# A change to a kernel

A Trainium2 kernel in raw Bass. Each change is traced through the code before it is run; then its result is given, and at the end why.

## The inputs

From the reference program:

~~~python
D_MODEL = 1024
BATCH = 1
SEQ = 512
DEPTH = 1
POOL_WINDOWS = (2, 4, 8, 16)
POOL_GROUPS = len(POOL_WINDOWS)
POOL_GROUP_DIM = D_MODEL // 16
POOL_WIDTH = POOL_GROUPS * POOL_GROUP_DIM
ATTN_PATTERNS = ((128, 1), (512, 4), (2048, 16))
N_ATTN_GROUPS = len(ATTN_PATTERNS)
HEAD_DIM = 64
HEADS_PER_GROUP = 4
N_ATTN_HEADS = N_ATTN_GROUPS * HEADS_PER_GROUP
ATTN_WIDTH = N_ATTN_HEADS * HEAD_DIM
ATTN_OUT_WIDTH = HEADS_PER_GROUP * HEAD_DIM
ROPE_THETA = 10000.0
BLOCK = 128
N_BRANCHES = 2
IN_WIDTH = POOL_WIDTH + 3 * ATTN_WIDTH + N_BRANCHES * D_MODEL
D_FF = ((8 * D_MODEL // 3 + 255) // 256) * 256
N_MOD = 9
EPS = 1e-6
DEPTH_2 = 2
N_MIXERS = 2
N_CONV_LAYERS = (DEPTH_2 + N_MIXERS - 1) // N_MIXERS
N_ATTN_LAYERS = DEPTH_2 // N_MIXERS
CONV_WIDTH = 3
N_HEADS = 16
KV_LATENT = 128
N_IDX_HEADS = 8
IDX_DIM = 64
TOPK_MAX = 256
Q_BLOCK = 128
ATTN_IN_WIDTH = N_HEADS * KV_LATENT + KV_LATENT + N_IDX_HEADS * IDX_DIM + IDX_DIM + N_IDX_HEADS
N_BUCKETS = 32
def setup_inputs(seed=0):
    out = dict(first_inputs(seed))
    for name, value in second_inputs(seed + 1).items():
        if name != "x":
            out[name + "_2"] = value
    return out
def setup_inputs(seed=0):
    import zlib
    import numpy as np
    out = dict(_drawn_inputs(seed))
    spreads = {}
    factors = {'g_norm_ffn1': 4.297,
     'g_norm_mix': 4.205,
     'pool_scale': 2.729,
     'g_norm_ffn2': 4.483,
     'kv_norm_g_2': 8.0,
     'kidx_ln_g_2': 8.0,
     'kidx_ln_b_2': 8.0,
     'router_bg_2': 6.78,
     'router_be_2': 8.0}
    for name, (base, spread) in spreads.items():
        noise = np.random.default_rng([zlib.crc32(name.encode()), seed]).standard_normal(out[name].shape)
        drawn = base * np.exp(spread * noise) if base else spread * noise
        out[name] = __import__('jax').numpy.asarray(drawn.astype(out[name].dtype))
    for name, factor in factors.items():
        out[name] = (out[name] * factor).astype(out[name].dtype)
    return out
~~~

## The kernel

This version passes the check below. Parts that the changes do not touch are left out, as marked.

~~~python
from contextlib import ExitStack
import numpy as np
import concourse.bass as bass
from concourse import mybir
F32 = mybir.dt.float32
I32 = mybir.dt.int32
U32 = mybir.dt.uint32
F32R = mybir.dt.float32r
ALU = mybir.AluOpType
ACT = mybir.ActivationFunctionType
AXX = mybir.AxisListType.X
P = 128
SEQ = 512
D = 1024
KT = D // P
TT = SEQ // P
FF = 2816
FT = FF // P
# ... lines 19 to 29 left out
IDX_DIM = 64
# ... lines 31 to 40 left out
QUAD = 4
# ... lines 42 to 44 left out
CHUNK = 2048
# ... lines 46 to 60 left out
CC = {}
# ... lines 62 to 88 left out
        for half in range(2):
# ... lines 90 to 102 left out
        self.eng, self.sem, self.n = eng, sem, 0
# ... lines 104 to 108 left out
def build(nc, A, out):
    with ExitStack() as ctx:
# ... lines 111 to 113 left out
        def sem(name):
            if name not in _sems:
                _sems[name] = ctx.enter_context(nc.semaphore(name))
            return _sems[name]
        H = sb("H", [P, KT, SEQ])
        HT = H[:].rearrange("p k s -> p (k s)").rearrange("p (t d) -> p t d", t=TT)
        with nc.sbuf_tensor("U", [P, KT, SEQ], F32) as U:
# ... lines 121 to 127 left out
        mod = sb("mod", [P, 72])
        gains = sb("gains", [P, 24])
        gates = sb("gates", [P, 24])
# ... lines 131 to 136 left out
        ones = sb("ones", [P, P])
        epsc = sb("epsc", [P, 3])
        plan_ = sb("plan", [P, 4])
        diag = sb("diag", [P, TT, P])
        small = sb("small", [P, 64])
# ... lines 142 to 148 left out
        with nc.sbuf_tensor("arena", [P, 28544], F32) as arena, nc.sbuf_tensor("ring", [P, RING, CHUNK], F32) as ring:
# ... lines 150 to 152 left out
        bank = [ctx.enter_context(nc.psum_tensor(f"bank{i}", [P, 512], F32)) for i in range(8)]
        ident = keep[:, CC["ident"]:CC["ident"] + P]
        causal = keep[:, CC["causal"]:CC["causal"] + P]
        before = keep[:, CC["before"]:CC["before"] + P]
# ... lines 157 to 173 left out
        def col(name, i=0):
            return par[:, PC[name] + i:PC[name] + i + 1]
        spread = nc.dram_tensor("bias_spread", [P, HEADS2, 640], F32, kind="Internal").ap()
# ... lines 177 to 183 left out
        UP = (rounded(12288, KT, SEQ), rounded(16384, KT, SEQ))
# ... lines 185 to 188 left out
        UM = (ring_low[:, 4:6].rearrange("p r c -> p (r c)").rearrange("p (k s) -> p k s", k=KT),
              SEL[:].rearrange("p t d -> p (t d)").rearrange("p (k s) -> p k s", k=KT))
# ... lines 191 to 283 left out
        def out_slot(name, q):
            return 4 * ((q + (name == "dsa_out")) % 2)
        def turned_banks(j, t):
# ... lines 287 to 300 stand in the diff
            return H_AT[i] + 4 + 4 * th + d + 1
        def sum_bank(t, h):
# ... lines 303 to 408 left out
                    held[0], held[1], held[4], held[5] = [("mix_tile", MIX + v) for v in (14, 16, 16, 16)]
# ... lines 410 to 416 left out
        splits, split_at = [], {}
        for name, which, ns in [
# ... lines 419 to 426 left out
                ("conv_out", "a", range(first["conv_out"], first["conv_out"] + 4)),
                ("dsa_qi", "b", range(1, 3)),
                ("dsa_q", "b", range(3, 11)),
                ("dsa_out", "b", range(first["dsa_out"], first["dsa_out"] + 8))]:
# ... lines 431 to 437 stand in the diff
            n_ += m
        def high(i):
# ... lines 440 to 463 left out
                return ("mix_tile", MIX) if g else None
# ... lines 465 to 472 left out
                return ("t_low", tiles_at["ffn1_out"] + FT + 12)
# ... lines 474 to 488 left out
        OUTS = ("ffn0_out", "mix_out", "ffn1_out", "conv_out", "dsa_out")
# ... lines 490 to 537 left out
                sp.wait_ge(sem("t_low"), tiles_at[name] + (2 * HEADS2 if layer else KT))
# ... lines 539 to 544 left out
                sp.wait_ge(sem(name + "_used"), 8 if layer else 4)
# ... lines 546 to 587 left out
        def _(pool):
# ... lines 589 to 609 left out
            pool.wait_ge(sem("ffn0_out_used"), 12)
# ... lines 611 to 645 left out
            for layer in range(2):
# ... lines 647 to 658 left out
                else:
# ... lines 660 to 669 left out
                    shifted = bass.AP(spread.tensor, P - 1, [[HEADS2 * 640 - 1, P], [640, HEADS2], [1, SEQ]])
# ... lines 671 to 690 left out
        def _(act):
# ... lines 692 to 703 left out
            def weights_high(i, j=None, more=0):
                which, n = splits[i]
                landed(act, which, n, more)
                if i >= WBUF and high_free(i):
                    s, v = high_free(i)
                    act.wait_ge(sem(s), v if j is None else j)
                buf, nk, cols = high(i)
                A_(buf, ring[:, slots[which][n], 0:nk * cols], ACT.Copy).then_inc(sem("w_high"), 1)
            def tile_high(dst, src):
                A_(dst, src, ACT.Copy).then_inc(sem("t_high"), 1)
            def out_high(name, kts, rhs, dst, ready, norm_no=None, staged=False):
                n = 2 * -(-kts // 4)
                for q in range(n):
# ... lines 717 to 720 left out
                    if (kts > KT or q < n // 2) and (q or not staged):
                        if kts > KT and q >= 2:
                            act.wait_ge(sem(name + "_used"), q - 1)
# ... lines 724 to 730 left out
                    if q == n // 2 + 1 and norm_no is not None:
                        squares(norm_no, range(4))
            def squares(i, tiles):
# ... lines 734 to 759 stand in the diff
                C = slice(CHUNK // 2 * part, CHUNK // 2 * part + CHUNK // 2)
                made = A_(high(i)[0][:, C], ring[:, slots[which][n], C], ACT.Copy)
                if part == 0:
# ... lines 763 to 765 left out
            def first_norm():
# ... lines 767 to 769 left out
                A_(small[:, 48:52], small[:, 60:64], ACT.Sqrt, scale=1.0 / D, bias=epsc[:, 0:1]).then_inc(sem("root"), 1)
# ... lines 771 to 775 left out
                def tile(k):
                    act.wait_ge(sem("normed"), k + 1)
                    A_(UP[0][:, k], U[:, k], ACT.Identity, bias=mod[:, k:k + 1]).then_inc(sem("t_high"), 1)
# ... lines 779 to 793 left out
            def ffn(i):
# ... lines 795 to 815 left out
                act.wait_ge(sem("t_low"), tiles_at[f"ffn{i}"] + KT * (1 + i))
# ... lines 817 to 820 left out
                def ready(k):
# ... lines 822 to 843 left out
                A_(UQ[0][:, :, P * t:P * t + P], U[:, :, P * t:P * t + P], ACT.Copy).then_inc(sem("t_high"), 1)
# ... lines 845 to 896 left out
            def moe(l):
# ... lines 898 to 921 left out
                def rows_low(i):
                    act.wait_ge(sem("turn_xtp"), i * 2 + 1)
                    for k in range(4):
                        x = A_(XW[:, k], bank[2][:, P * k:P * k + P], ACT.Identity, scale=gpart[:, l, k:k + 1],
                               bias=gpart[:, 2 + l, k:k + 1])
# ... lines 927 to 958 left out
                n = last_turn(act, l)
                with act.Fori(i0 + 1, n) as i:
# ... lines 961 to 969 stand in the diff
            weights_high(split_at["mix"] + 1)
            weights_high(split_at["mix"] + 2)
# ... lines 972 to 976 left out
            for m in range(MIX):
                act.wait_ge(sem("mix_tile"), m + 1)
# ... lines 979 to 999 left out
                act.wait_ge(sem("mix_tile"), MIX + g + 1)
# ... lines 1001 to 1029 left out
            turned(7)
            branch_gate(15)
# ... lines 1032 to 1075 stand in the diff
                weights_high(split_at["conv"] + i)
            norm_in_halves(3)
            weights_high(split_at["conv"] + 2)
# ... lines 1079 to 1123 left out
            for qb in range(1, TT):
                for h in range(IDX_HEADS):
# ... lines 1126 to 1128 left out
                    A_(IR[:, m % 2, 0:(qb + 1) * P], bank[m % 4][:, 0:(qb + 1) * P], ACT.Relu,
                       scale=IDX_DIM ** -0.5).then_inc(sem("idx_relu"), 1)
# ... lines 1131 to 1165 left out
        def _(dve):
            st = Steps(dve, sem("dve_step"))
            TSc, STT, TTn = nc.vector.tensor_scalar, nc.vector.scalar_tensor_tensor, nc.vector.tensor_tensor
            def seq(ins):
                st.did(ins)
                st.wait()
# ... lines 1172 to 1209 left out
            def weights_low(i, j=None):
                dve.wait_ge(sem("w_high"), (i if j is None else j) + 1)
                n = slots[splits[i][0]][splits[i][1]]
                buf, nk, cols = high(i)
                TTn(ring_low[:, n, 0:nk * cols], ring[:, n, 0:nk * cols], buf.bitcast(F32), ALU.subtract)\
                    .then_inc(sem("w_low"), 1)
            def tile_low(m, pair, at, src):
                dve.wait_ge(sem("t_high"), m + 1)
                TTn(pair[1][:, at], src, pair[0][:, at].bitcast(F32), ALU.subtract).then_inc(sem("t_low"), 1)
            def out_low(name, kts, rhs, pair, first_half, presum=None, idle={}, half_at=None, staged=False):
                n = 2 * -(-kts // 4)
                m = tiles_at[name]
# ... lines 1222 to 1228 stand in the diff
                        weights_low(split_at[name] + q)
                    if name != "mix_out" and (kts > KT or q < n // 2):
# ... lines 1231 to 1237 left out
                    if presum is not None and q == min(n // 2 + 2, n - 1):
                        dve.wait_ge(sem("squares"), H_AT[presum] + 4)
# ... lines 1240 to 1242 left out
                        TTn(U[:, 0], U[:, 0], U[:, 2], ALU.add).then_inc(sem("presum"), 1)
            def roots(i):
                dve.wait_ge(sem("root"), i + 1)
# ... lines 1246 to 1270 stand in the diff
                    dve.wait_ge(silu, j + (base + 1))
                    dve.wait_ge(b, j + (base + 1))
# ... lines 1273 to 1283 left out
                def out_ada(m):
                    ada(first["ffn0_out"] + 2 + m, ADA_FFN - 2 + m, ADA_FFN - 2 + m)
# ... lines 1286 to 1313 left out
                def modulation():
# ... lines 1315 to 1324 left out
                    modulated_gates(1)
                    modulated_gains(2)
# ... lines 1327 to 1333 stand in the diff
                else:
                    dve.wait_ge(sem(name + "_used"), n * (half + 1))
            def gated_add(name, n, gate, half):
                for d in range(4):
                    k = 4 * half + d
                    bank_ready(name, n, half, d)
                    STT(out=H[:, k], in0=bank[k ^ out_first(name)][:], scalar=gates[:, gate + k:gate + k + 1], in1=H[:, k],
                        op0=ALU.mult, op1=ALU.add).then_inc(sem("h"), 1)
            def deep_add(j, t, half, src):
                n = 4 * j + (4 + t if half else t) + 1
                h = HT[:, t, 512 * half:512 * half + 512]
                STT(out=h, in0=h, scalar=ALPHA, in1=src, op0=ALU.mult, op1=ALU.add).then_inc(sem("ht"), 1)
# ... lines 1346 to 1367 left out
            def stored(t):
# ... lines 1369 to 1373 left out
                for h in range(2):
                    C = slice(512 * h, 512 * h + 512)
# ... lines 1376 to 1433 left out
                TSc(ang, ang, top, -top, ALU.min, ALU.max).then_inc(sem("angles"), 1)
# ... lines 1435 to 1437 left out
            def vector(g):
# ... lines 1439 to 1443 left out
                if g % 2 == 0:
                    C = slice(2 * g, 2 * g + 4)
                    seq(STT(out=gains[:, C], in0=mod[:, c:c + 4], scalar=1.0, in1=par[:, PC["g_ffn1"] + 2 * g:PC["g_ffn1"] + 2 * g + 4],
                            op0=ALU.add, op1=ALU.mult))
            def first_low(i, part):
                dve.wait_ge(*((sem("act_step"), TT + i + 1), (sem("w_high"), i + 1))[part])
                n = slots["a"][splits[i][1]]
                C = slice(CHUNK // 2 * part, CHUNK // 2 * part + CHUNK // 2)
                TTn(ring_low[:, n, C], ring[:, n, C], high(i)[0][:, C].bitcast(F32), ALU.subtract)\
                    .then_inc(sem(("opening", "w_low")[part]), 1)
            def normed(k):
                STT(out=U[:, k], in0=H[:, k], scalar=gains[:, k:k + 1], in1=bank[6][:],
                    op0=ALU.mult, op1=ALU.mult).then_inc(sem("normed"), 1)
            def rest_of(k):
                dve.wait_ge(sem("t_high"), tiles_at["ffn0"] + k + 1)
                STT(out=UP[1][:, k], in0=U[:, k], scalar=mod[:, k:k + 1], in1=UP[0][:, k].bitcast(F32),
                    op0=ALU.add, op1=ALU.subtract).then_inc(sem("t_low"), 1)
# ... lines 1461 to 1470 left out
            dve.wait_ge(sem("rstd"), 1)
# ... lines 1472 to 1485 left out
            for k in range(4, KT):
                normed(k)
            vector(3)
# ... lines 1489 to 1503 stand in the diff
            dve.wait_ge(sem("mix_const"), 48)
            for r in range(12):
# ... lines 1506 to 1560 left out
            for d in range(KT):
# ... lines 1562 to 1568 left out
                if d == 1:
                    weights_low(split_at["mix_out"])
                if d:
# ... lines 1572 to 1638 stand in the diff
            ffn(1)
            weights_low(split_at["conv"])
            weights_low(split_at["conv"] + 1)
# ... lines 1642 to 1655 left out
                    tile_low(tiles_at["conv_out"] + d - 2, EARLY, d - 2, BC[:, d - 2])
# ... lines 1657 to 1671 left out
            def moe(l):
# ... lines 1673 to 1680 left out
                whole = r[:, 272:288].bitcast(I32)
# ... lines 1682 to 1801 left out
                def rest(i):
                    for h in range(2):
                        dve.wait_ge(sem("turn_yh"), i * 2 + (h + 1))
                        STT(out=YL[:, h], in0=bank[4 + h][:], scalar=WL, in1=YH[:, h].bitcast(F32),
                            op0=ALU.mult, op1=ALU.subtract).then_inc(sem("turn_yl"), 1)
# ... lines 1807 to 1849 left out
                dve.wait_ge(sem("t_high"), tiles_at["dsa_q"] + t + 1)
                C = slice(P * t, P * t + P)
                TTn(UQ[1][:, :, C], U[:, :, C], UQ[0][:, :, C].bitcast(F32), ALU.subtract).then_inc(sem("t_low"), 1)
# ... lines 1853 to 1969 left out
                            tile_low(tiles_at["dsa_out"] + k, UP, out_slot("dsa_out", 0) + k, Q2[:, k])
# ... lines 1971 to 1977 left out
        def _(pe):
            mm, tp = nc.tensor.matmul, nc.tensor.transpose
# ... lines 1980 to 1995 left out
            def ada_sums(g):
                pe.wait_ge(sem("ada_row"), g + 1)
                if g:
                    pe.wait_ge(sem("ada_mod"), 2 * g)
# ... lines 2000 to 2021 stand in the diff
                        pe.wait_ge(sem("squares"), half_count(i, k - 4, th))
                    else:
                        pe.wait_ge(sem("presum"), i)
                    for t in range(2 * th, 2 * th + 2):
                        x = mm(HALF_SUMS[th][:, t - 2 * th:t - 2 * th + 1], U[:, k, P * t:P * t + P], ones[:, 0:1],
                               start=(k == 4 and t == 2 * th), stop=(k == KT - 1 and t == 2 * th + 1))
                if tiles[-1] == KT - 1:
                    x.then_inc(sem("sumsq"), 1)
            def half_rstd(i, th):
                for t in range(2 * th, 2 * th + 2):
                    pe.wait_ge(sem("diag"), TT * i + t + 1)
                    x = mm(HALF_RSTD[th][:, P * (t - 2 * th):P * (t - 2 * th) + P], ones[:], diag[:, t], start=True, stop=True)
                x.then_inc(sem("rstd"), 1)
            def pair_by_halves(i, parts_of, banks, chunks, ready):
                C = half_tokens(0)
                for which in range(2):
                    pe.wait_ge(sem("w_low"), chunks[which] + 1)
                for n, k in enumerate(TILES[i]):
                    pe.wait_ge(sem("t_low"), tiles_at[parts_of] + n + 1)
# ... lines 2041 to 2053 left out
                C = half_tokens(1)
# ... lines 2055 to 2057 left out
                            pe.wait_ge(sem("t_low"), tiles_at[parts_of] + KT + n + 1)
# ... lines 2059 to 2091 left out
                    pe.wait_ge(sem("t_low"), tiles_at["ffn0"] + k + 1)
# ... lines 2093 to 2110 left out
                        pe.wait_ge(sem("t_low"), tiles_at["ffn0"] + k + 1)
# ... lines 2112 to 2126 left out
                                pe.wait_ge(sem("t_low"), tiles_at[f"ffn{i}"] + k + 1)
# ... lines 2128 to 2148 left out
            def outproj(name, kts, x, norm_no=None):
                i, t = split_at[name], tiles_at[name]
                n = -(-kts // 4)
                def product(half, c, k, d, th=None):
# ... lines 2153 to 2155 left out
                    if th is None:
                        dst, C = bank[(4 * half + d) ^ out_first(name)][:], slice(0, SEQ)
                    else:
                        dst, C = bank[d + 4 * (1 - th)][:, 0:256], half_tokens(th)
# ... lines 2160 to 2164 left out
                            pe.wait_ge(sem("t_low"), t + k + (kts if kts > KT else 0) + 1)
# ... lines 2166 to 2169 left out
                    last.then_inc(sem(name + "_used"), 1)
                def last_by_halves(no, chunks):
                    for th in range(2):
                        if th:
                            half_sums(no, 0, (4, 0, 5))
                        for c in chunks:
# ... lines 2176 to 2181 left out
                                        pe.wait_ge(sem("t_low"), t + kts + k + 1)
# ... lines 2183 to 2189 left out
                                    last.then_inc(sem(name + "_used"), 1)
                                continue
                            if th == 0:
                                pe.wait_ge(sem("t_low"), t + kts + (kts if kts > KT else 0))
                            for d in range(4):
                                for k in tiles:
                                    last = product(1, c, k, d, th)
                                last.then_inc(*((sem(name + "_used"), 1) if th and d == 3 else (sem("out_bank"), 1)))
# ... lines 2198 to 2201 left out
                for half in range(2):
                    for c in range(n):
                        tiles = range(4 * c, min(4 * c + 4, kts))
                        a0, a1 = {"ffn0_out": (ADA_FIRST, ADA_FFN), "ffn1_out": (ADA_FFN, ADA_ALL)}.get(name, (0, 0))
                        if a1 and half == 0 and c == (2 if norm_no == 3 else 4):
                            pe.wait_ge(sem("ffn_g"), FT * (1 + (name == "ffn1_out")))
# ... lines 2208 to 2215 stand in the diff
                                continue
                            pe.wait_ge(sem("w_low"), i + n + c + 1)
                            chunk_by_halves(norm_no, c)
                            continue
                        pe.wait_ge(sem("w_low"), i + half * n + c + 1)
                        if half == 0 or c < n - 1:
                            for k in tiles:
                                pe.wait_ge(sem("t_low"), t + k + (half * kts if kts > KT else 0) + 1)
                                for d in range(4):
# ... lines 2225 to 2232 stand in the diff
                                last = product(half, c, k, d)
                            if d < 3:
# ... lines 2235 to 2242 stand in the diff
                    q = half * n + c
                    at = out_slot(name, q) + k - 4 * c
# ... lines 2245 to 2250 left out
                def ready(half, c):
# ... lines 2252 to 2255 left out
                    pe.wait_ge(sem("t_low"), tl + 4 * c + 4 + (kts if half and kts > KT else 0))
# ... lines 2257 to 2261 left out
                    last.then_inc(sem(name + "_used"), 1)
# ... lines 2263 to 2269 left out
                            last.then_inc(sem(name + "_used"), 1)
# ... lines 2271 to 2273 left out
                        last.then_inc(sem("out_bank"), 1)
# ... lines 2275 to 2291 left out
            def logits_of(l, t):
                for k in range(4):
                    for half, ready in enumerate(("u_low", "u_high")):
                        pe.wait_ge(sem(ready), 32 * l + 4 * t + (k if t else 3) + 1)
                        x = mm(bank[0][:, 72 * t:72 * t + 72], U[:, 4 * half + k, P * t:P * t + P], rw[:, l, 4 * half + k],
# ... lines 2297 to 2313 stand in the diff
                    c, j = (m - 4) // 2, m % 2
# ... lines 2315 to 2321 stand in the diff
                    t = m - 18
                    pe.wait_ge(sem("w_low"), split_at["mix"] + 9)
# ... lines 2324 to 2329 left out
                x.then_inc(sem("mix_tile"), 1)
            pe.wait_ge(sem("pool_d"), 1)
            pe.wait_ge(sem("wpool"), 64)
            for k in range(2):
                mm(bank[6 + k][:], wpool[:, k], PD[:, k], start=True, stop=True).then_inc(sem("yp_mm"), 1)
# ... lines 2335 to 2352 left out
                x.then_inc(sem("mix_tile"), 1)
# ... lines 2354 to 2390 left out
            for d in range(KT):
# ... lines 2392 to 2395 left out
                for b, y in enumerate((YP, YA)):
                    for k in range(2):
                        x = mm(bank[(2 * d + b) % 4][:], chunk("a", n + b)[:, k, P * d:P * d + P], y[:, k],
                               start=(k == 0), stop=(k == 1))
                x.then_inc(sem("merge_ab"), 1)
# ... lines 2401 to 2407 stand in the diff
                    x = tp(bank[6 + g % 2][:, P * k:P * k + P], U[:, 4 * (g % 2) + k, P * (g // 2):P * (g // 2) + P], ident)
                x.then_inc(sem("side_tp"), 1)
# ... lines 2410 to 2608 left out
                pe.wait_ge(sem("t_high"), tiles_at["dsa_q"] + t + 1)
# ... lines 2610 to 2620 left out
                pe.wait_ge(sem("t_low"), tiles_at["dsa_q"] + t + 1)
# ... lines 2622 to 2740 left out
~~~

## The check

Each version is built for the chip and then run in the instruction-level simulator with its race detector on. The run must end, and the outputs must be finite and agree with the reference within bounds. A version can fail by a data race, a semaphore race, a deadlock, NaN or inf, wrong values, a read of memory that it has not written, or a refusal by the build. The simulator fills memory that was never written with NaN and refuses most reads of bytes that still belong to an earlier tile.

## Change 1, to the kernel above

~~~diff
--- before.py
+++ after.py
@@ -287,14 +287,13 @@
             return tail_banks(t) if j == 1 else (bank[t], bank[4 + t])
         def out_first(name):
             return 4 if name in ("ffn0_out", "mix_out", "ffn1_out") else 0
-        norm_sums = bank[4]
         HALF_SUMS = (bank[4][:, 256:258], bank[7][:, 256:258])
         HALF_RSTD = (bank[5][:, 256:512], bank[6][:, 256:512])
         def conv_bank(d, which):
             return bank[{(0, 2): 4, (1, 1): 2}.get((d, which), 3 * (d % 2) + which)]
-        H_AT = {1: 0, 2: 8, 3: 20}
-        TILES = {2: tuple(range(KT)), 3: (6, 7, 0, 1, 2, 3, 4, 5)}
-        OUT_BANK = {"ffn0_out": 0, "mix_out": 3, "ffn1_out": 10, "conv_out": 17, "dsa_out": 20}
+        H_AT = {1: 0, 2: 12, 3: 24}
+        TILES = {1: tuple(range(KT)), 2: tuple(range(KT)), 3: (6, 7, 0, 1, 2, 3, 4, 5)}
+        OUT_BANK = {"ffn0_out": 0, "mix_out": 7, "ffn1_out": 14, "conv_out": 21, "dsa_out": 24}
         def half_tokens(th):
             return slice(256 * th, 256 * th + 256)
         def half_count(i, d, th):
@@ -431,7 +430,7 @@
             split_at[name] = len(splits)
             splits += [(which, n) for n in ns]
         tiles_at, n_ = {}, 0
-        for name, m in (("ffn0", KT), ("ffn0_out", 2 * FT), ("mix", KT), ("mix_out", KT), ("ffn1", 2 * KT), ("ffn1_out", 2 * FT),
+        for name, m in (("ffn0", KT), ("ffn0_out", 2 * FT), ("mix", 2 * KT), ("mix_out", KT), ("ffn1", 2 * KT), ("ffn1_out", 2 * FT),
                         ("conv", 2 * KT), ("conv_out", KT), ("dsa_q", TT),
                         ("dsa_out", 2 * HEADS2)):
             tiles_at[name] = n_
@@ -734,26 +733,6 @@
                 for k in tiles:
                     act.wait_ge(sem("h"), H_AT[i] + k + 1)
                     A_(U[:, k], H[:, k], ACT.Square).then_inc(sem("squares"), 1)
-            def norm(i, shift, split=False):
-                A_(small[:, 56:57], epsc[:, 0:1], ACT.Sqrt)
-                squares(i, range(4, KT))
-                act.wait_ge(sem("sumsq"), i)
-                A_(small[:, 48:52], norm_sums[:, 0:4] if i else small[:, 60:64], ACT.Sqrt, scale=1.0 / D,
-                   bias=epsc[:, 0:1]).then_inc(sem("root"), 1)
-                if i == 1:
-                    weights_high(split_at["mix"])
-                for k in range(KT):
-                    act.wait_ge(sem("normed"), 8 * i + k + 1)
-                    if split:
-                        A_(UP[0][:, k], U[:, k], ACT.Identity, bias=shift(k)).then_inc(sem("t_high"), 1)
-                        continue
-                    A_(U[:, k], U[:, k], ACT.Identity, bias=shift(k)).then_inc(sem("u"), 1)
-                    if k:
-                        act.wait_ge(sem("u"), k)
-                        tile_high(UM[0][:, k - 1], U[:, k - 1])
-                if i == 1:
-                    act.wait_ge(sem("u"), KT)
-                    tile_high(UM[0][:, KT - 1], U[:, KT - 1])
             def first_high(i, part):
                 which, n = splits[i]
                 landed(act, which, n)
@@ -961,9 +940,81 @@
                     one_turn(i, True)
                 one_turn(n, False)
                 return n
+            def square(i, th, d):
+                act.wait_ge(sem("h"), half_count(i, d, th))
+                C = half_tokens(th)
+                A_(U[:, 4 + d, C], H[:, 4 + d, C], ACT.Square).then_inc(sem("squares"), 1)
+            def root(i, th):
+                act.wait_ge(sem("sumsq"), 2 * i - 1 + th)
+                A_(small[:, 48 + 2 * th:50 + 2 * th], HALF_SUMS[th], ACT.Sqrt, scale=1.0 / D,
+                   bias=epsc[:, 0:1]).then_inc(sem("root"), 1)
+            def tile_half(i, th, n):
+                k, C = TILES[i][n], half_tokens(th)
+                act.wait_ge(sem("normed"), KT + 16 * (i - 1) + 8 * th + n + 1)
+                if i == 3 and th == 0 and n in (0, 2, 6):
+                    act.wait_ge(sem("ffn1_out_used"), {0: 10, 2: 11, 6: 12}[n])
+                shift = mod[:, 48 + k:49 + k] if i == 2 else epsc[:, 2:3]
+                A_(UP[0][:, k, C], U[:, k, C], ACT.Identity, bias=shift).then_inc(sem("t_high"), 1)
+            def norm_in_halves(i):
+                A_(small[:, 56:57], epsc[:, 0:1], ACT.Sqrt)
+                for d in range(4):
+                    square(i, 0, d)
+                if i == 2:
+                    square(i, 1, 0)
+                    root(i, 0)
+                    square(i, 1, 1)
+                    square(i, 1, 2)
+                    tile_half(i, 0, 0)
+                else:
+                    root(i, 0)
+                    tile_half(i, 0, 0)
+                    for d in range(3):
+                        square(i, 1, d)
+                square(i, 1, 3)
+                for n in range(1, 4):
+                    tile_half(i, 0, n)
+                root(i, 1)
+                for n in range(4, KT):
+                    tile_half(i, 0, n)
+                for n in range(KT):
+                    tile_half(i, 1, n)
+            def shifted(th, n):
+                k, C = TILES[1][n], half_tokens(th)
+                act.wait_ge(sem("normed"), KT + 8 * th + n + 1)
+                A_(U[:, k, C], U[:, k, C], ACT.Identity, bias=mod[:, 24 + k:25 + k]).then_inc(sem("u"), 1)
+            def shifted_high(th, n):
+                k, C = TILES[1][n], half_tokens(th)
+                act.wait_ge(sem("u"), 8 * th + n + 1)
+                tile_high(UM[0][:, k, C], U[:, k, C])
+            def first_norm_in_halves():
+                A_(small[:, 56:57], epsc[:, 0:1], ACT.Sqrt)
+                for d in range(4):
+                    square(1, 0, d)
+                root(1, 0)
+                shifted(0, 0)
+                shifted(0, 1)
+                for d in range(3):
+                    square(1, 1, d)
+                shifted(0, 2)
+                square(1, 1, 3)
+                for n in range(3, 6):
+                    shifted(0, n)
+                root(1, 1)
+                for n in range(6, KT):
+                    shifted(0, n)
+                act.wait_ge(sem("ffn0_out_used"), 12)
+                for n in range(KT):
+                    shifted_high(0, n)
+                for n in range(4):
+                    shifted(1, n)
+                weights_high(split_at["mix"])
+                for n in range(4, KT):
+                    shifted(1, n)
+                for n in range(KT):
+                    shifted_high(1, n)
             first_norm()
             ffn(0)
-            norm(1, lambda k: mod[:, 24 + k:25 + k])
+            first_norm_in_halves()
             act.wait_ge(sem("angles"), 1)
             A_(sinT, TB[:, 0], ACT.Sin, scale=turn_sign).then_inc(sem("tables"), 1)
             A_(cosT, TB[:, 1], ACT.Sin).then_inc(sem("tables"), 1)
@@ -1032,44 +1083,6 @@
             out_high("mix_out", KT, lambda k: MG[:, k], UP_MIX, lambda k: act.wait_ge(sem("merged"), k + 1), 2)
             weights_high(split_at["ffn1"])
             weights_high(split_at["ffn1"] + 1)
-            def square(i, th, d):
-                act.wait_ge(sem("h"), half_count(i, d, th))
-                C = half_tokens(th)
-                A_(U[:, 4 + d, C], H[:, 4 + d, C], ACT.Square).then_inc(sem("squares"), 1)
-            def root(i, th):
-                act.wait_ge(sem("sumsq"), 2 * i - 2 + th)
-                A_(small[:, 48 + 2 * th:50 + 2 * th], HALF_SUMS[th], ACT.Sqrt, scale=1.0 / D,
-                   bias=epsc[:, 0:1]).then_inc(sem("root"), 1)
-            def tile_half(i, th, n):
-                k, C = TILES[i][n], half_tokens(th)
-                act.wait_ge(sem("normed"), 16 * (i - 1) + 8 * th + n + 1)
-                if i == 3 and th == 0 and n in (0, 2, 6):
-                    act.wait_ge(sem("ffn1_out_used"), {0: 10, 2: 11, 6: 12}[n])
-                shift = mod[:, 48 + k:49 + k] if i == 2 else epsc[:, 2:3]
-                A_(UP[0][:, k, C], U[:, k, C], ACT.Identity, bias=shift).then_inc(sem("t_high"), 1)
-            def norm_in_halves(i):
-                A_(small[:, 56:57], epsc[:, 0:1], ACT.Sqrt)
-                for d in range(4):
-                    square(i, 0, d)
-                if i == 2:
-                    square(i, 1, 0)
-                    root(i, 0)
-                    square(i, 1, 1)
-                    square(i, 1, 2)
-                    tile_half(i, 0, 0)
-                else:
-                    root(i, 0)
-                    tile_half(i, 0, 0)
-                    for d in range(3):
-                        square(i, 1, d)
-                square(i, 1, 3)
-                for n in range(1, 4):
-                    tile_half(i, 0, n)
-                root(i, 1)
-                for n in range(4, KT):
-                    tile_half(i, 0, n)
-                for n in range(KT):
-                    tile_half(i, 1, n)
             norm_in_halves(2)
             ffn(1)
             for i in range(2):
@@ -1222,7 +1235,7 @@
                 for q in range(n):
                     if q in idle:
                         idle[q]()
-                    by_halves = presum in (2, 3)
+                    by_halves = presum is not None
                     if q == (half_at or n // 2 + 1) and not by_halves:
                         first_half()
                     if q:
@@ -1246,25 +1259,6 @@
                 seq(nc.vector.reciprocal(small[:, 52:56], small[:, 48:52]))
                 for t in range(TT):
                     TSc(diag[:, t], ident, small[:, 52 + t:53 + t], None, ALU.mult).then_inc(sem("diag"), 1)
-            def norm(i, gain, parts_of=None, shift=None):
-                roots(i)
-                dve.wait_ge(sem("rstd"), i + 1)
-                def rest(k):
-                    dve.wait_ge(sem("t_high"), tiles_at[parts_of] + k + 1)
-                    high_part = UP[0][:, k].bitcast(F32)
-                    if shift is None:
-                        i = TTn(UP[1][:, k], U[:, k], high_part, ALU.subtract)
-                    else:
-                        i = STT(out=UP[1][:, k], in0=U[:, k], scalar=shift(k), in1=high_part,
-                                op0=ALU.add, op1=ALU.subtract)
-                    i.then_inc(sem("t_low"), 1)
-                for k in range(KT):
-                    STT(out=U[:, k], in0=H[:, k], scalar=gain(k), in1=bank[6][:],
-                        op0=ALU.mult, op1=ALU.mult).then_inc(sem("normed"), 1)
-                    if parts_of and k:
-                        rest(k - 1)
-                if parts_of:
-                    rest(KT - 1)
             def ffn(i):
                 b, g, silu, base, s0 = sem("ffn_b"), sem("ffn_g"), sem("ffn_silu"), FT * i, split_at[f"ffn{i}"]
                 def tile(j, r):
@@ -1327,7 +1321,98 @@
                     st.wait()
                 out_low(f"ffn{i}_out", FT, lambda k: G[:, k], UP,
                         lambda: gated_add(f"ffn{i}_out", 6, 16 * i, 0), 1 + 2 * i,
-                        {4: modulation} if i else {2: lambda: out_ada(0), 3: lambda: out_ada(1), 5: angles, 6: modulation}, staged=True)
+                        {4: modulation} if i else {2: lambda: out_ada(0), 3: lambda: out_ada(1), 4: angles, 5: modulation}, staged=True)
+            def gated_half(i, th, d):
+                name, gate, whole = {1: ("ffn0_out", 0, 12), 2: ("mix_out", 8, 4), 3: ("ffn1_out", 16, 12)}[i]
+                n, k, C = 4 * th + d, 4 + d, half_tokens(th)
+                if n < 7:
+                    dve.wait_ge(sem("out_bank"), OUT_BANK[name] + n + 1)
+                else:
+                    dve.wait_ge(sem(name + "_used"), whole)
+                STT(out=H[:, k, C], in0=bank[d + 4 * (1 - th)][:, 0:256], scalar=gates[:, gate + k:gate + k + 1], in1=H[:, k, C],
+                    op0=ALU.mult, op1=ALU.add).then_inc(sem("h"), 1)
+            def half_roots(i, th):
+                dve.wait_ge(sem("root"), 2 * i + th)
+                seq(nc.vector.reciprocal(small[:, 52 + 2 * th:54 + 2 * th], small[:, 48 + 2 * th:50 + 2 * th]))
+                for t in range(2 * th, 2 * th + 2):
+                    TSc(diag[:, t], ident, small[:, 52 + t:53 + t], None, ALU.mult).then_inc(sem("diag"), 1)
+            def normed_half(i, th, n):
+                k, C = TILES[i][n], half_tokens(th)
+                if n == 0:
+                    dve.wait_ge(sem("rstd"), 2 * i + th)
+                gain = gains[:, 8 * i + k:8 * i + k + 1] if i < 3 else col("g_final", k)
+                STT(out=U[:, k, C], in0=H[:, k, C], scalar=gain, in1=HALF_RSTD[th],
+                    op0=ALU.mult, op1=ALU.mult).then_inc(sem("normed"), 1)
+            def rest_half(i, th, n):
+                k, C = TILES[i][n], half_tokens(th)
+                dve.wait_ge(sem("t_high"), tiles_at[{2: "ffn1", 3: "conv"}[i]] + 8 * th + n + 1)
+                part = UP[0][:, k, C].bitcast(F32)
+                if i == 2:
+                    x = STT(out=UP[1][:, k, C], in0=U[:, k, C], scalar=mod[:, 48 + k:49 + k], in1=part,
+                            op0=ALU.add, op1=ALU.subtract)
+                else:
+                    x = TTn(UP[1][:, k, C], U[:, k, C], part, ALU.subtract)
+                x.then_inc(sem("t_low"), 1)
+            def norm_in_halves(i):
+                for d in range(4):
+                    gated_half(i, 0, d)
+                if i == 2:
+                    gated_half(i, 1, 0)
+                    half_roots(i, 0)
+                    gated_half(i, 1, 1)
+                    normed_half(i, 0, 0)
+                    normed_half(i, 0, 1)
+                    gated_half(i, 1, 2)
+                    rest_half(i, 0, 0)
+                else:
+                    half_roots(i, 0)
+                    normed_half(i, 0, 0)
+                    normed_half(i, 0, 1)
+                    rest_half(i, 0, 0)
+                    for d in range(3):
+                        gated_half(i, 1, d)
+                gated_half(i, 1, 3)
+                for n in range(1, KT):
+                    if n == 5:
+                        half_roots(i, 1)
+                    if n + 1 < KT:
+                        normed_half(i, 0, n + 1)
+                    rest_half(i, 0, n)
+                for n in range(KT):
+                    normed_half(i, 1, n)
+                    if n:
+                        rest_half(i, 1, n - 1)
+                rest_half(i, 1, KT - 1)
+            def shifted_low(th, n):
+                k, C = TILES[1][n], half_tokens(th)
+                if th == 0 or n < KT - 1:
+                    dve.wait_ge(sem("v_mm"), 8 * th + n + 1)
+                else:
+                    dve.wait_ge(sem("mix_tile"), 4)
+                dve.wait_ge(sem("t_high"), tiles_at["mix"] + 8 * th + n + 1)
+                TTn(UM[1][:, k, C], U[:, k, C], UM[0][:, k, C].bitcast(F32), ALU.subtract).then_inc(sem("t_low"), 1)
+            def first_norm_in_halves():
+                for d in range(4):
+                    gated_half(1, 0, d)
+                half_roots(1, 0)
+                normed_half(1, 0, 0)
+                normed_half(1, 0, 1)
+                for d in range(3):
+                    gated_half(1, 1, d)
+                normed_half(1, 0, 2)
+                gated_half(1, 1, 3)
+                for n in range(3, KT):
+                    normed_half(1, 0, n)
+                half_roots(1, 1)
+                for n in range(3):
+                    shifted_low(0, n)
+                for n in range(KT):
+                    normed_half(1, 1, n)
+                    if n < 5:
+                        shifted_low(0, 3 + n)
+                weights_low(split_at["mix"])
+                for n in range(KT):
+                    shifted_low(1, n)
             def bank_ready(name, n, half, d):
                 if half and d < 3:
                     dve.wait_ge(sem("out_bank"), OUT_BANK[name] + d + 1)
@@ -1489,15 +1574,7 @@
             for k in range(4, KT):
                 rest_of(k)
             ffn(0)
-            gated_add("ffn0_out", 6, 0, 1)
-            norm(1, lambda k: gains[:, 8 + k:9 + k])
-            weights_low(split_at["mix"])
-            for k in range(KT):
-                if k < KT - 1:
-                    dve.wait_ge(sem("v_mm"), k + 1)
-                else:
-                    dve.wait_ge(sem("mix_tile"), 4)
-                tile_low(tiles_at["mix"] + k, UM, k, U[:, k])
+            first_norm_in_halves()
             weights_low(split_at["mix"] + 1)
             dve.wait_ge(sem("tables"), 2)
             weights_low(split_at["mix"] + 2)
@@ -1572,67 +1649,6 @@
                     tile_low(tiles_at["mix_out"] + d - 1, UP_MIX, d - 1, MG[:, d - 1])
             tile_low(tiles_at["mix_out"] + KT - 1, UP_MIX, KT - 1, MG[:, KT - 1])
             out_low("mix_out", KT, lambda k: MG[:, k], UP_MIX, lambda: gated_add("mix_out", 2, 8, 0), 2)
-            def gated_half(i, th, d):
-                name, gate, whole = {2: ("mix_out", 8, 4), 3: ("ffn1_out", 16, 12)}[i]
-                n, k, C = 4 * th + d, 4 + d, half_tokens(th)
-                if n < 7:
-                    dve.wait_ge(sem("out_bank"), OUT_BANK[name] + n + 1)
-                else:
-                    dve.wait_ge(sem(name + "_used"), whole)
-                STT(out=H[:, k, C], in0=bank[d + 4 * (1 - th)][:, 0:256], scalar=gates[:, gate + k:gate + k + 1], in1=H[:, k, C],
-                    op0=ALU.mult, op1=ALU.add).then_inc(sem("h"), 1)
-            def half_roots(i, th):
-                dve.wait_ge(sem("root"), 2 * i - 1 + th)
-                seq(nc.vector.reciprocal(small[:, 52 + 2 * th:54 + 2 * th], small[:, 48 + 2 * th:50 + 2 * th]))
-                for t in range(2 * th, 2 * th + 2):
-                    TSc(diag[:, t], ident, small[:, 52 + t:53 + t], None, ALU.mult).then_inc(sem("diag"), 1)
-            def normed_half(i, th, n):
-                k, C = TILES[i][n], half_tokens(th)
-                if n == 0:
-                    dve.wait_ge(sem("rstd"), 2 * i - 1 + th)
-                gain = gains[:, 16 + k:17 + k] if i == 2 else col("g_final", k)
-                STT(out=U[:, k, C], in0=H[:, k, C], scalar=gain, in1=HALF_RSTD[th],
-                    op0=ALU.mult, op1=ALU.mult).then_inc(sem("normed"), 1)
-            def rest_half(i, th, n):
-                k, C = TILES[i][n], half_tokens(th)
-                dve.wait_ge(sem("t_high"), tiles_at[{2: "ffn1", 3: "conv"}[i]] + 8 * th + n + 1)
-                part = UP[0][:, k, C].bitcast(F32)
-                if i == 2:
-                    x = STT(out=UP[1][:, k, C], in0=U[:, k, C], scalar=mod[:, 48 + k:49 + k], in1=part,
-                            op0=ALU.add, op1=ALU.subtract)
-                else:
-                    x = TTn(UP[1][:, k, C], U[:, k, C], part, ALU.subtract)
-                x.then_inc(sem("t_low"), 1)
-            def norm_in_halves(i):
-                for d in range(4):
-                    gated_half(i, 0, d)
-                if i == 2:
-                    gated_half(i, 1, 0)
-                    half_roots(i, 0)
-                    gated_half(i, 1, 1)
-                    normed_half(i, 0, 0)
-                    normed_half(i, 0, 1)
-                    gated_half(i, 1, 2)
-                    rest_half(i, 0, 0)
-                else:
-                    half_roots(i, 0)
-                    normed_half(i, 0, 0)
-                    normed_half(i, 0, 1)
-                    rest_half(i, 0, 0)
-                    for d in range(3):
-                        gated_half(i, 1, d)
-                gated_half(i, 1, 3)
-                for n in range(1, KT):
-                    if n == 5:
-                        half_roots(i, 1)
-                    if n + 1 < KT:
-                        normed_half(i, 0, n + 1)
-                    rest_half(i, 0, n)
-                for n in range(KT):
-                    normed_half(i, 1, n)
-                    if n:
-                        rest_half(i, 1, n - 1)
-                rest_half(i, 1, KT - 1)
             weights_low(split_at["ffn1"])
             weights_low(split_at["ffn1"] + 1)
             norm_in_halves(2)
@@ -2000,22 +2016,11 @@
                 for q in range(4):
                     x = mm(bank[7][:, 4 * g + q:4 * g + q + 1], AROW[:, g % 2, P * q:P * q + P], ones[:, 0:1], start=True, stop=True)
                 x.then_inc(sem("ada_sum"), 1)
-            def sums(i, k, first_, ready, n):
-                pe.wait_ge(sem(ready), n)
-                for t in range(TT):
-                    x = mm(norm_sums[:, t:t + 1], U[:, k, P * t:P * t + P], ones[:, 0:1],
-                           start=(first_ and t == 0), stop=(k == KT - 1 and t == TT - 1))
-                if k == KT - 1:
-                    x.then_inc(sem("sumsq"), 1)
             def rstd(i):
                 for t in range(TT):
                     pe.wait_ge(sem("diag"), TT * i + t + 1)
                     x = mm(bank[6][:, P * t:P * t + P], ones[:], diag[:, t], start=True, stop=True)
                 x.then_inc(sem("rstd"), 1)
-            def norm(i):
-                for k in range(5, KT):
-                    sums(i, k, k == 0, "squares", 8 * (i - 1) + k + 1)
-                rstd(i)
             def half_sums(i, th, tiles):
                 for k in tiles:
                     if k:
@@ -2208,8 +2213,8 @@
                             ada_fold(a0, a1)
                         if a1 and half == 1 and c == 0:
                             pe.wait_ge(sem("ada_mod"), a1)
-                        if half and norm_no in (2, 3):
-                            chunks = (n - 2, n - 1) if norm_no == 3 else (n - 1,)
+                        if half and norm_no is not None:
+                            chunks = (n - 1,) if norm_no == 2 else (n - 2, n - 1)
                             if c in chunks:
                                 if c == chunks[0]:
                                     last_by_halves(norm_no, chunks)
@@ -2225,8 +2230,6 @@
                                     last = product(half, c, k, d)
                             last.then_inc(sem(name + "_used"), 1)
                             continue
-                        if norm_no is not None:
-                            sums(norm_no, 0, True, "presum", 1 + OUTS.index(name))
                         pe.wait_ge(sem("t_low"), t + kts + (kts if kts > KT else 0))
                         for d in range(4):
                             for k in tiles:
@@ -2235,8 +2238,6 @@
                                 last.then_inc(sem("out_bank"), 1)
                             else:
                                 last.then_inc(sem(name + "_used"), 1)
-                            if d == 2 and norm_no is not None:
-                                sums(norm_no, 4, False, "squares", 8 * norm_no - 3)
             def token_output(name, kts, x, turn, logits):
                 i, tl, n = split_at[name], tiles_at[name], kts // 4
                 def product(half, c, k, t):
@@ -2297,17 +2298,25 @@
                                start=(k == half == 0), stop=(k == 3 and half == 1))
                 x.then_inc(sem("moe_logits"), 1)
             ffn(0)
-            norm(1)
             landed(pe, "a", mix_at[7])
             w = chunk("a", mix_at[7])
-            for k in range(KT):
-                pe.wait_ge(sem("u"), k + 1)
-                for t in range(TT):
-                    x = mm(bank[t][:, 0:256], U[:, k, P * t:P * t + P], w[:, k, :], start=(k == 0), stop=(k == KT - 1))
-                    if k == KT - 1:
-                        x.then_inc(sem("mix_tile"), 1)
-                if k < KT - 1:
-                    x.then_inc(sem("v_mm"), 1)
+            for th in range(2):
+                for n, k in enumerate(TILES[1]):
+                    pe.wait_ge(sem("u"), 8 * th + n + 1)
+                    for t in range(2 * th, 2 * th + 2):
+                        if n == 0:
+                            pe.wait_ge(sem("h"), half_count(1, t, 1))
+                        x = mm(bank[t][:, 0:256], U[:, k, P * t:P * t + P], w[:, k, :], start=(n == 0), stop=(n == KT - 1))
+                        if n == KT - 1 and (th or t == 0):
+                            x.then_inc(sem("mix_tile"), 1)
+                    if th == 0 or n < KT - 1:
+                        x.then_inc(sem("v_mm"), 1)
+                    if th == 0 and n == 0:
+                        half_sums(1, 1, (4, 0, 5, 6))
+                    if th == 0 and n == 1:
+                        half_sums(1, 1, (7,))
+                    if th == 0 and n == 4:
+                        half_rstd(1, 1)
             for m in range(4, MIX):
                 pe.wait_ge(sem("mix_evac"), m - 3)
                 if m < 18:
@@ -2315,7 +2324,7 @@
                     pe.wait_ge(sem("w_low"), split_at["mix"] + c + 1)
                     for k in range(KT):
                         if m == 4:
-                            pe.wait_ge(sem("t_low"), tiles_at["mix"] + k + 1)
+                            pe.wait_ge(sem("t_low"), tiles_at["mix"] + KT + k + 1)
                         x = passes(bank[m % 4][:], both(split_at["mix"] + c), (k, slice(P * j, P * j + P)),
                                    (UM[0][:, k], UM[1][:, k]), k == 0, k == KT - 1)
                 else:
@@ -2401,7 +2410,7 @@
             outproj("mix_out", KT, UP_MIX, 2)
             ffn(1)
             def residual(g):
-                pe.wait_ge(sem("normed"), 48)
+                pe.wait_ge(sem("normed"), 56)
                 if g >= 2:
                     pe.wait_ge(sem("side_out"), g)
                 for k in range(4):
~~~

### Trace

1. The diff, hunk by hunk.
- Constants: `norm_sums` goes; `H_AT`, `TILES`, `OUT_BANK` are renumbered. Semaphores `h`, `squares`, `out_bank`.
- `("mix", 2 * KT)`: every later `tiles_at` moves by 8 (`t_high`, `t_low`).
- ACT: old `norm` goes. `square`, `root`, `tile_half`, `norm_in_halves` move up with new offsets. `shifted`, `shifted_high`, `first_norm_in_halves` are new (U, UM[0], `u`, `t_high`).
- DVE: `by_halves = presum is not None`; old `norm` goes; `angles` and `modulation` run one chunk earlier; half functions move up; `shifted_low` and `first_norm_in_halves` are new (U, UM[1], `v_mm`, `mix_tile`, `t_low`).
- PE: `sums` and `norm` go; `outproj` goes by halves for norm 1 too; the v product is split by token halves (banks 0 to 3, `u`, `mix_tile`, `v_mm`); the wait of m == 4 gains KT; `residual` waits for 56.

2. `h` and `squares`. ffn0_out gives 4 from `gated_add` and 8 from `gated_half`, 12 in all, so `H_AT[2]` = 12. mix_out adds 12, so `H_AT[3]` = 24. Four `squares` in `out_high` plus eight in `square` keep the same pace. These agree.

3. `out_bank`. `last_by_halves` gives 4 for th 0 and 3 for th 1, because (th 1, d 3) increments `_used`. Seven per projection gives 0, 7, 14, 21, and conv_out's three give 24. These agree.

4. `sumsq`, `root`, `rstd`, `normed`, `diag`.
- `sumsq`: two per norm. `root(i, th)` waits for 2i-1+th, so 1, 2 for norm 1; 3, 4 for norm 2; 5, 6 for norm 3.
- `root`: one from `first_norm`, so `half_roots(1, 0)` waits for 2 and `half_roots(1, 1)` for 3.
- `rstd`: `normed_half` at n == 0 waits for 2 and 3.
- `normed`: 8 from the first norm, then 16 for each of three, 56 in all. `tile_half` and `shifted` start from KT, and `residual` waits for 56.
- `diag`: `half_rstd(1, th)` waits for 4+t+1, which continues the first norm's four.
All of these hold.

5. Does anything launch `half_sums` and `half_rstd` for (1, 0)? `last_by_halves` prints `half_sums(no, 0, (4, 0, 5))`. The rest is left out, so nothing is concluded there.

6. PSUM during the v product. Half 1 of ffn0_out puts th 0 in banks 4 to 7 and th 1 in banks 0 to 3. The product writes bank t only after `pe.wait_ge(sem("h"), half_count(1, t, 1))`, which is the `gated_half(1, 1, t)` that evacuates it. For t = 0 that is h >= 9, for t = 3 it is 12. `half_sums(1, 1)` starts a group in bank 7 at columns 256:258. Its first matmul waits for squares 9, which follows h 9 and so follows the th 0 read of bank 7 (h 8). The v groups stand in other banks, so this `start` clears none of their has_written bits, given the bank-wide clearing that the PSUM page of the Trainium skill describes. No conflict is found here.

7. U in place. `normed_half(1, 0, n)` writes columns 0:256 after rstd 2. The th 1 sums read columns 256:512, and those are overwritten only after rstd 3, which `half_rstd(1, 1)` issues after the sums. `shifted` waits for `normed`, and PE waits for `u` >= 8*th+n+1 in ACT's own order. U[:, k, C] is ordered.

8. UM. UM[0] overlays ring_low slots 4:6; `act.wait_ge(sem("ffn0_out_used"), 12)` precedes its first write. `t_high` order is (0, 0..7) then (1, 0..7), the same as `t_low` in `shifted_low`, so `tiles_at["mix"] + KT + k + 1` on PE covers both halves of tile k. The TTn operands in UM[1] are SBUF on VectorE, as before.

9. Can the three engines block one another before the end of the v product? PE at th 0, n 4 runs `half_rstd(1, 1)`. It needs diag 7 and 8, from `half_roots(1, 1)`, after normed_half(1, 0, 7), which needs only rstd 2. ACT's `root(1, 1)` needs sumsq 2, which PE issues at n 1, and PE needs u 2, issued earlier. DVE's `shifted_low(0, 0)` needs v_mm 1 and `t_high`; ACT reaches `shifted_high` after u 8. `weights_low(split_at["mix"])` needs ACT's `weights_high` after shifted(1, 3), and normed_half(1, 1, 3) comes before it on DVE. No cycle up to here.

10. The increments of the v product, by hand. The lines are `if n == KT - 1 and (th or t == 0): x.then_inc(sem("mix_tile"), 1)` and `if th == 0 or n < KT - 1: x.then_inc(sem("v_mm"), 1)`.
- th 0, n 0 to 6: v_mm goes to 7, no mix_tile.
- th 0, n 7, t 0: mix_tile = 1. t 1: the condition is (0 or False), so no mix_tile; this x increments v_mm to 8.
- th 1, n 0 to 6: v_mm goes to 15.
- th 1, n 7, t 2: mix_tile = 2. t 3: mix_tile = 3.
The removed loop incremented mix_tile for each of four t. The new one ends at 3, with the bank 1 tile giving none.

11. Who waits for four? `shifted_low(1, 7)` takes the else branch: `dve.wait_ge(sem("mix_tile"), 4)`. Only after it comes the TTn that makes `t_low` reach tiles_at["mix"] + 16. The next mix_tile increment is PE's at the end of m == 4. PE passes `mix_evac` >= 1 if ACT evacuates tile 0 on mix_tile 1. In m == 4 at k = 7 it then waits `pe.wait_ge(sem("t_low"), tiles_at["mix"] + KT + k + 1)`, which is tiles_at["mix"] + 16. `t_low` stands at tiles_at["mix"] + 15. PE waits for DVE's sixteenth low tile, and DVE waits for PE's fourth mix_tile. Both queues are in program order and neither wait has another source: the other printed mix_tile increments come after m == 4 on PE, and DVE is the engine that gives `t_low`. This is a closed cycle on every schedule.

12. Could a later increment rescue it? ACT's loop waits for m+1, so it stops at m = 3 for mix_tile 4 as well. It only reads the semaphore. Nothing breaks the cycle.

13. Remaining places. `modulation` at q 5 in ffn0: PE's fold stands before its wait for chunk c = 4, and DVE has already given w_low for chunks 0 to 4, so the fold can run. The memory that `angles` uses is in left-out lines, so its earlier place is not judged. The chunks tuple for norm 1 is (n-2, n-1), as for norm 3, and `_used` ends at 12.

14. Weighing. The counters renumbered across the kernel agree, and the PSUM and U accesses are ordered by `h`, `squares` and `rstd`. The missing fourth `mix_tile` is certain and is met at the end of the first mix norm, before any output. No race is found in the printed lines ahead of it. The forecast is a deadlock, with DVE on mix_tile >= 4 and PE on the last `t_low` of mix.

Verdict before the run: it deadlocks (chance of passing: 3 in 100).

### Result

The version deadlocked.

~~~text
DeadlockException: Deadlock detected!
simulate(): machine quiescent with 14 timeline(s) still parked — deadlock:
  Core 0: PE waits for DVE, DVE waits for PE.
  The program has branches, so an instruction said to be still to come may never run.
  Core 0: PE is stuck at I-8569 (Matmult, kernel.py:2088): t_low (Sem124) is 67 and must be >= 68. DVE I-3976 (TensorTensor, kernel.py:1393) would add 1, but comes 1 instruction after I-3975, where DVE is stuck; 128 more instructions would add to it.
  Core 0: DVE is stuck at I-3975 (EventSemaphore, just before kernel.py:1393): mix_tile (Sem112) is 3 and must be >= 4. PE I-8571 (Matmult, kernel.py:2088) would add 1, but comes 2 instructions after I-8569, where PE is stuck; 33 more instructions would add to it.
  Core 0: ACT is stuck at I-1323 (Activation, kernel.py:696): mix_tile (Sem112) is 3 and must be >= 4. PE I-8571 (Matmult, ke
~~~

## Trying a fix

Steps 10 and 11 found this: PE at line 2088 wants t_low 68 and has 67; DVE is parked on mix_tile 3 of 4. The repair must signal the bank 1 tile; its last matmul carries v_mm, so DVE's wait moves to mix_tile there.

~~~diff
--- before.py
+++ after.py
@@ -1386,8 +1386,8 @@
             def shifted_low(th, n):
                 k, C = TILES[1][n], half_tokens(th)
-                if th == 0 or n < KT - 1:
-                    dve.wait_ge(sem("v_mm"), 8 * th + n + 1)
+                if n < KT - 1:
+                    dve.wait_ge(sem("v_mm"), 7 * th + n + 1)
                 else:
-                    dve.wait_ge(sem("mix_tile"), 4)
+                    dve.wait_ge(sem("mix_tile"), 2 * th + 2)
                 dve.wait_ge(sem("t_high"), tiles_at["mix"] + 8 * th + n + 1)
                 TTn(UM[1][:, k, C], U[:, k, C], UM[0][:, k, C].bitcast(F32), ALU.subtract).then_inc(sem("t_low"), 1)
@@ -2308,7 +2308,7 @@
                             pe.wait_ge(sem("h"), half_count(1, t, 1))
                         x = mm(bank[t][:, 0:256], U[:, k, P * t:P * t + P], w[:, k, :], start=(n == 0), stop=(n == KT - 1))
-                        if n == KT - 1 and (th or t == 0):
+                        if n == KT - 1:
                             x.then_inc(sem("mix_tile"), 1)
-                    if th == 0 or n < KT - 1:
+                    if n < KT - 1:
                         x.then_inc(sem("v_mm"), 1)
                     if th == 0 and n == 0:
~~~

Each of the four v tiles now gives one mix_tile, so the counts of DVE, ACT and all later tiles return to those of the passing kernel. v_mm runs to 7 in each half, 14 in all, which 7 * th + n + 1 matches, and shifted_low(0, 7) waits for mix_tile 2. No matmul carries two increments. The remaining risk is a second fault behind the deadlock: a left-out wait on u or v_mm, or a place that angles shares. Chance of passing: 80 in 100.

The patched version passed the check.

The pass confirms that four `mix_tile` counts and the matching waits end the deadlock, and it shows no fault in the left-out places that the forecast feared; the patched version was not run on a chip. The patch cures the fault. It adds no order: `shifted_low(0, 7)` still waits for the same bank 1 matmul, now through `mix_tile`. Nothing of the change is given up, and the printed lines show no other place to mend.

## Why change 1 failed

The deciding rule is in the code: each queue stops at its own wait, and the only increments that could release it stand behind the other's wait. Before the change the v product counted `mix_tile` for all four t, ahead of PE's wait on `t_low`. A chip would very likely hang too (not run); the debugging page of the Trainium skill names unsatisfiable semaphore waits as a cause of hangs.

The trace in hindsight. Step 10 decided it by running the guards by hand, step 11 closed the cycle, and step 12 placed ACT where the message does. Steps 5 and 13 left the rest of `last_by_halves` and the memory of `angles` open, because those lines are not printed. The message settles the counts of step 5: its `t_low` count means that `shifted_low(1, 6)` ran, so `normed_half(1, 1, 0)` had passed `rstd` 3. The printed v product gives only one of those three counts, so the left-out lines did launch the norm for (1, 0). It does not settle the memory of `angles`. The pass of the patched version, which leaves both places alone, shows no fault there in the simulator.

To carry over. When one loop that counts a semaphore per bank is split into halves with conditions on the increments, add up every semaphore over all trips and compare each total with the largest wait that must be met before the next increment in program order.
